# A change to a kernel

A Trainium2 kernel in raw Bass. Each change is traced through the code before it is run; then its result is given, and at the end why.

## The inputs

From the reference program:

~~~python
D_MODEL = 1024
BATCH = 1
SEQ = 512
DEPTH = 2
GRID_W = 64
CTX_LEN = 256
NORM_EPS = 1e-6
ROPE_BASE = 10000.0
N_MOD = 6
MLA_HEADS = 8
MLA_Q_LORA = 384
MLA_KV_LORA = 256
MLA_NOPE = 64
MLA_ROPE = 32
MLA_V = 64
MLA_WIDTH = MLA_HEADS * MLA_V
MLA_SCALE = (MLA_NOPE + MLA_ROPE) ** -0.5
ATTN_Q_BLOCK = 128
POOL_WINDOWS = (2, 4, 8, 16)
POOL_GROUPS = 4
POOL_GROUP_DIM = 128
POOL_WIDTH = POOL_GROUPS * POOL_GROUP_DIM
SWA_Q_HEADS = 8
SWA_KV_HEADS = 2
SWA_HEAD_DIM = 64
SWA_WINDOW = 128
SWA_BLOCK = 128
SWA_WIDTH = SWA_Q_HEADS * SWA_HEAD_DIM
SWA_SCALE = SWA_HEAD_DIM ** -0.5
N_BRANCHES = 3
IN_SPLITS = (MLA_Q_LORA, MLA_KV_LORA, MLA_ROPE, POOL_WIDTH, SWA_Q_HEADS * SWA_HEAD_DIM, SWA_KV_HEADS * SWA_HEAD_DIM, SWA_KV_HEADS * SWA_HEAD_DIM, N_BRANCHES * D_MODEL)
IN_OFFSETS = tuple(sum(IN_SPLITS[:j]) for j in range(len(IN_SPLITS) + 1))
IN_WIDTH = IN_OFFSETS[-1]
N_EXPERTS = 64
TOP_K = 8
N_GROUPS = 8
TOPK_GROUPS = 4
D_EXPERT = 256
D_SHARED = 256
~~~

The reference program's inputs, by name, type and shape:

~~~text
x: float32 [1, 512, 1024]
c: float32 [1, 1024]
ctx: float32 [1, 256, 1024]
c_ctx: float32 [1024]
w_mod: float32 [2, 1024, 6144]
b_mod: float32 [2, 6144]
g_mix: float32 [2, 1024]
g_ffn: float32 [2, 1024]
w_in: float32 [2, 1024, 5024]
g_mla_q: float32 [2, 384]
g_mla_kv: float32 [2, 256]
w_mla_uq: float32 [2, 384, 768]
w_mla_ukv: float32 [2, 256, 1024]
w_pool: float32 [2, 4, 128, 128]
pool_scale: float32 [2, 512]
swa_sink: float32 [2, 8]
w_br_mla: float32 [2, 512, 1024]
w_br_pool: float32 [2, 512, 1024]
w_br_swa: float32 [2, 512, 1024]
w_out: float32 [2, 1024, 1024]
w_router: float32 [2, 1024, 64]
router_bias: float32 [2, 64]
w_exp_gate: float32 [2, 64, 1024, 256]
w_exp_up: float32 [2, 64, 1024, 256]
w_exp_down: float32 [2, 64, 256, 1024]
w_sh_gate: float32 [2, 1024, 256]
w_sh_up: float32 [2, 1024, 256]
w_sh_down: float32 [2, 256, 1024]
g_final: float32 [1024]
~~~

## The kernel

This version passes the check below. Parts that the changes do not touch are left out, as marked.

~~~python
from contextlib import ExitStack
import concourse.bass as bass
from concourse import mybir
F32, F32R, BF16, I32 = mybir.dt.float32, mybir.dt.float32r, mybir.dt.bfloat16, mybir.dt.int32
ALU, ACT, AX = mybir.AluOpType, mybir.ActivationFunctionType, mybir.AxisListType
P = 128
D, DEPTH, SEQ, CTX = 1024, 2, 512, 256
DK = D // P
TOK = CTX + SEQ
NT, CT = TOK // P, CTX // P
EPS = 1e-6
QL, KVL, ROPE, POOLW, SWQ, SWKV = 384, 256, 32, 512, 512, 128
OFF_CQ, OFF_CKV, OFF_U, OFF_QS, OFF_KS, OFF_G = 0, 384, 672, 1184, 1696, 1952
HEADS, NOPE, VD, HD = 8, 64, 64, 64
MLA_SCALE, SWA_SCALE = (NOPE + ROPE) ** -0.5, HD ** -0.5
PIECES = 20
HALF = [2 + 2 * k for k in range(DK)]
GATE_PANELS = 3 * (D // 256)
E, DE, TOPK, GROUPS, KEEP = 64, 256, 8, 8, 4
ROUTED = 2.5
NEG = -1e30
UW = 800
UC, UL = 8, 8 + CTX + 16
MAXB = TOK // P
TABN = 120
UNROLL = 4
HROW = D + E
RING, SLOT = 3, 4096
NVEC = 73
V_B, V_GM, V_GF, V_PS, V_GQ, V_GKV = 0, 48, 56, 64, 68, 71
CONSTS = {}
# ... lines 32 to 37 left out
NCONST = _at
MASK, MASK2 = 640, 512
def active(l):
    return list(range(NT)) if l < DEPTH - 1 else list(range(CT, NT))
def max_blocks(l):
    return (len(active(l)) * P * TOPK + E * (P - 1)) // P
def max_turns(l):
    return -(-max_blocks(l) // UNROLL) * UNROLL
class Job:
    def __init__(self, kind, args, drain, slot, fill, count):
        self.kind, self.args, self.drain, self.slot, self.fill, self.count = kind, args, drain, slot, fill, count
def make_plan():
    jobs, names, panels = [], {}, []
    counts = {"act": 0, "dve": 0}
    def add(kind, *args, drain=None, panel=None):
        if drain is None:
            jobs.append(Job(kind, args, None, None, None, None))
            return
        counts[drain] += 1
        n = counts["act"] + counts["dve"]
        job = Job(kind, args, drain, (n - 1) % 3, n, counts[drain])
        jobs.append(job)
        names[(kind,) + args] = job
        for p in (panel if isinstance(panel, list) else [panel] if panel else []):
            if not panels or all(q[0] != p for q in panels):
                panels.append([p, job])
            for q in panels:
                if q[0] == p:
                    q[1] = job
    def modulation(l, p, *between):
        add("modr", l, p, drain="act", panel=("mod", l, p))
        for kind, args, kw in between:
            add(kind, *args, **kw)
        add("mod", l, p, drain="dve")
    rest = [(0, p) for p in range(4, 12)] + [(l, p) for l in range(1, DEPTH) for p in range(12)]
    def more_modulation(*between):
        if rest:
            modulation(*rest.pop(0), *between)
        else:
            for kind, args, kw in between:
                add(kind, *args, **kw)
    def attention(l, br):
        items = [(t, h) for t in active(l) for h in range(HEADS)]
        late = []
        add("S", l, br, 0, drain="act" if br == "m" else "dve")
        for i in range(len(items) + 2):
            if l == 0 and i in {"m": (3, 10, 17), "s": (16, 32)}[br]:
                more_modulation()
            if i + 1 < len(items):
                add("S", l, br, i + 1, drain="act" if br == "m" else "dve")
            if i < len(items):
                add("T", l, br, i, drain="act" if i % 2 else "dve")
            for t in late:
                add("yT", l, br, t, drain="act")
            late = []
            if 1 <= i <= len(items):
                add("PV", l, br, i - 1)
                if items[i - 1][1] == HEADS - 1:
                    late.append(items[i - 1][0])
    alt = ["act", "dve"]
    add("cvec", drain="act")
    for l in range(DEPTH):
        add("vec", l, drain="dve")
    for p in range(4):
        modulation(0, p)
    for l in range(DEPTH):
        A = active(l)
        for k in range(DK):
            add("h", l, k, drain=alt[k % 2])
        for c in range(2):
            add("ckv", l, c, drain="act", panel=("ckv", l))
        add("kr", l, drain="act", panel=("ckv", l))
        more_modulation(("rk", (l,), dict(drain="dve")))
        add("krp", l, drain="dve")
        for c in range(3):
            add("cq", l, c, drain="act", panel=("cq", l))
        more_modulation(("rq", (l,), dict(drain="dve")))
        for j in range(4):
            add("kn", l, j, drain=alt[j % 2], panel=("ukv", l))
        for t in range(NT):
            add("v", l, t, drain=alt[t % 2], panel=("ukv", l))
        more_modulation()
        for j in range(2):
            add("qr", l, j, drain="act", panel=("uq", l))
            add("qrp", l, j, drain="dve")
        for j in range(4):
            add("qn", l, j, drain=alt[j % 2], panel=("uq", l))
        attention(l, "m")
        add("ks", l, drain="act", panel=("ks", l))
        add("ksp", l, drain="dve")
        add("vs", l, drain="act", panel=("ks", l))
        for c in range(4):
            add("qs", l, c, drain="act", panel=[("qs", l), ("qs_high", l)])
            add("qsp", l, c, drain="dve")
        for c in range(4):
            add("u", l, c, drain="act", panel=("u", l))
        attention(l, "s")
        for g in range(4):
            add("pm", l, g, drain="dve", panel=("pm", l))
        for n2 in range(DK // 2):
            for b in range(3):
                jobs4 = [(k, (l, n2, b, c), dict(drain=e, panel=("merge", l, n2, b)))
                         for c in range(2) for k, e in (("g", "act"), ("b", "dve"))]
                add(jobs4[0][0], *jobs4[0][1], **jobs4[0][2])
                more_modulation(*jobs4[1:3])
                add(jobs4[3][0], *jobs4[3][1], **jobs4[3][2])
        assert not rest
        streams = (0, 1) if l < DEPTH - 1 else (0,)
        for which in ("gt1", "A2", "B2"):
            for s in streams:
                add("bc", l, which, s, drain="act")
        for i, t in enumerate(A):
            add("o", l, t, drain="dve", panel=[("wo", l, 0), ("wo", l, 1)])
            if i:
                add("f", l, A[i - 1], drain="act")
        for s in streams:
            add("bc", l, "gt2", s, drain="act")
        add("f", l, A[-1], drain="act")
        for t in A:
            add("r", l, t, drain="act", panel=("router", l))
        for i, t in enumerate(A):
            if i == len(A) - 1:
                for u in A:
                    add("pos", l, u, drain="dve")
                add("cnt", l, drain="dve")
                add("end", l, drain="dve")
                add("tab", l, drain="dve")
                add("first", l)
            add("sg", l, t, drain="dve", panel=("shgu", l))
            for u in A[i - 1:i] + (A[-1:] if i == len(A) - 1 else []):
                add("sT", l, u, drain="act")
                add("sd", l, u, drain="act", panel=("shd", l))
        add("moe", l)
    return jobs, names, panels
def build(nc, x, c, ctx, c_ctx, w_mod, b_mod, g_mix, g_ffn, w_in, g_mla_q, g_mla_kv, w_mla_uq, w_mla_ukv, w_pool,
          pool_scale, swa_sink, w_br_mla, w_br_pool, w_br_swa, w_out, w_router, router_bias, w_exp_gate, w_exp_up,
          w_exp_down, w_sh_gate, w_sh_up, w_sh_down, g_final, consts, mask, rope_mla, rope_swa, out):
    H = nc.dram_tensor("h_rows", [TOK + P, HROW], F32, kind="Internal").ap()
    ACC = [nc.dram_tensor(f"acc{i}", [TOK + P, D], F32, kind="Internal").ap() for i in range(2)]
    XS = nc.dram_tensor("x_saved", [TOK, D], F32, kind="Internal").ap()
    jobs, names, panels = make_plan()
    panel_no = {p[0]: n for n, p in enumerate(panels)}
    with ExitStack() as stack:
        def sb(name, n, dt=F32, rows=P):
            return stack.enter_context(nc.sbuf_tensor(name, [rows, n], dt))
        def sem(name):
            return stack.enter_context(nc.semaphore(name))
        start = {}
        def region(name, n):
            t = sb(name, n)
            start[name] = nc.sbuf_base - 4 * n
            return t
        XA = region("region_x", 6144)
        HT = region("region_h", 6144)
        Q = region("region_q", 6144)
        K = region("region_k", 6144)
        VY = region("region_v", 6144)
        C = region("region_c", 4608)
# ... lines 196 to 198 left out
        def cst(name, rows=P):
            a, b = CONSTS[name]
            return con[0:rows, a:b]
# ... lines 202 to 207 left out
        AB = sb("AB", DEPTH * 32)
# ... lines 209 to 226 left out
        def split_view(name, n):
            return nc.alloc_sbuf_tensor_at(f"{name}_split", [P, n], F32R, offset=start[name])[:]
# ... lines 229 to 233 left out
        def gate_weights(n):
            if n % 2 == 0:
                return [(0, Q_r[:, 3072:5120])]
            return [(0, Q_r[:, 5120:6144]), (4, C_r[:, 3072:4096])]
        XT = XA[:].rearrange("p (t d) -> p t d", t=NT)
# ... lines 239 to 244 left out
        def modrow(l, p):
            return VY[:, 4096:4608] if (l, p) < (0, 7) else C[:, 4096:4608]
        XN = Q[:].rearrange("p (t d) -> p t d", t=NT)
# ... lines 248 to 251 left out
        QT = Q[:].rearrange("p (h n) -> p h n", h=HEADS)
        KT = K[:].rearrange("p (h n) -> p h n", h=HEADS)
        V = VY[:, 0:3072].rearrange("p (t n) -> p t n", t=NT)
# ... lines 255 to 259 left out
        Y = {"m": Ym, "s": Ys}
# ... lines 261 to 263 left out
        QS = Q[:, 0:3072].rearrange("p (c n) -> p c n", c=4)
        KK = Q[:, 3072:4608].rearrange("p (c n) -> p c n", c=2)
        VS = Q[:, 4608:5376].rearrange("p (t n) -> p t n", t=NT)
        KS = Q[:, 5376:6144]
        U = K[:, 0:4 * UW].rearrange("p (c n) -> p c n", c=4)
        UT = K[:, 4 * UW:6 * UW].rearrange("p (c n) -> p c n", c=2)
        MG = K[:].rearrange("p (k n) -> p k n", k=DK)
        SG = C[:, 0:1536].rearrange("p (a n) -> p a n", a=2)
        mtmp = C[:, 1536:3072].rearrange("p (a n) -> p a n", a=2)
        BC = {("A2", 0): Q[:, 0:1024], ("A2", 1): Q[:, 1024:2048], ("B2", 0): Q[:, 2048:3072],
# ... lines 274 to 287 left out
        WSL = [K, VY]
# ... lines 289 to 291 left out
        PS = stack.enter_context(nc.psum_tensor("ps", [P, 4096], F32))
        slot = [PS[:, 1024 * i:1024 * i + 1024] for i in range(3)]
        OB = [PS[:, 3072:3584], PS[:, 3584:4096]]
# ... lines 295 to 323 left out
        L = [{n: sem(f"{n}_{l}") for n in ("wgu0", "wgu1", "wdn0", "wdn1", "gu_done", "tr_done", "hT_done", "idx_done",
# ... lines 325 to 328 left out
        def step(e, eng, ins):
            chain[e][1] += 1
            ins.then_inc(chain[e][0], 1)
            eng.wait_ge(chain[e][0], chain[e][1])
        def after(eng, *name):
            j = names[name]
            eng.wait_ge(drained[j.drain], j.count)
        def full(l, kind):
            return l < DEPTH - 1 or kind in ("ckv", "kr", "ks")
        def pview(ps, everything, rows=P):
            return ps[0:rows, :].rearrange("p (b n) -> p b n", b=2)[:, :, 0:TOK // 2] if everything else ps[0:rows, 0:SEQ]
        def sview(buf, everything):
            return buf.rearrange("p (b n) -> p b n", b=2) if everything else buf[:, CTX:TOK]
        def attn(l, br, i):
            t, h = active(l)[i // HEADS], i % HEADS
            if br == "m":
                return t, h, 0, [(0, 0, 512), (512, 512, 256)] if t >= CT else [(0, 0, CTX)]
            if t < CT:
                return t, h, 512, [(512, 0, CTX)]
            a, b = max(CT, t - 1), min(NT - 1, t + 1)
            n = (b - a + 1) * P
            return t, h, 512 - n, [(512 - n, a * P, n), (512, 0, CTX)]
        def key_tiles(l, br, i):
            return [k // P + j for _, k, n in attn(l, br, i)[3] for j in range(n // P)]
        def exp_no(l, i):
            return (HEADS * NT if l else 0) + i + 1
        def tile_no(l, br, t):
            return (2 * NT if l else 0) + (len(active(l)) if br == "s" else 0) + active(l).index(t)
        def column(l, which, s, k):
            if which in ("A1", "A2"):
                at = l * 32 + (16 if which == "A2" else 0) + 2 * k + s
                return AB[:, at:at + 1]
            at = l * 96 + 2 * (8 * {"sh1": 0, "gt1": 2, "B2": 3, "gt2": 5}[which] + k) + s
            return modT[:, at:at + 1]
        def norm_no(l, i):
            return [0, NT, 1 + NT + len(active(1))][l] + i + 1
        def roped_no(l, what):
            return 8 * l + {"k": 1, 0: 2, 1: 3, "s": 4}[what]
        def max_no(l, i):
            return (HEADS * NT if l else 0) + i + 1
        def sink_no(l, t):
            return (NT if l else 0) + active(l).index(t) + 1
        def loaded(eng, key):
            n = panel_no[key]
            per = {"merge": 2, "shgu": 2, "uq": 6, "ukv": 4, "qs_high": 0}
            loads = sum(16 * per.get(panels[i][0][0], 1) for i in range(n % RING, n + 1, RING))
            eng.wait_ge(s_panel[n % RING], loads)
            return SLOT * (n % RING)
        def split_piece(l, i):
            if i < 4:
                key, at = ("ks", l), 512 * i
            else:
                key, at = (("qs", l), 512 * (i - 4)) if i < 12 else (("u", l), 512 * (i - 12))
            at += SLOT * (panel_no[key] % RING)
            if i < 4:
                high = ring_r[:, at + 2048:at + 2560]
            elif i < 12:
                h0 = SLOT * (panel_no["qs_high", l] % RING) + 512 * (i - 4)
                high = ring_r[:, h0:h0 + 512]
            else:
                k = i - 12
                high = C_r[:, 512 + 512 * k:1024 + 512 * k] if k < 4 else VY_r[:, 512 * k - 1024:512 * k - 512]
            return key, at, high
        def split_now(kind, a):
            if kind == "S" and a[1] == "m" and 18 <= a[2] < 30:
                return [a[2] - 18]
            if kind in ("qs", "qsp"):
                return {1: [12, 13, 14], 2: [15, 16, 17], 3: [18, 19]}.get(a[1], [])
            return []
        def gate_panel(l, n2, b):
            return 3 * n2 + b
        def gate_no(n2, b, cc):
            return 6 * n2 + 2 * b + cc
        def gate_args(i):
            return i // 6, i % 6 // 2, i % 2
        def store_no(l, n):
            return 16 * ((NT // 2 if l else 0) + n // 2 + 1)
        block = stack.enter_context(nc.Block())
        def loop_end(eng):
            eng.drain().then_inc(loops_done, 1)
        @block.sync
        def _(sp):
            sp.dma_start(con[:], consts).then_inc(s_con, 16)
            sp.dma_start(vecs[0:8, :], c.rearrange("a (k p) -> (a k) p", p=P)).then_inc(s_vec, 16)
            sp.dma_start(vecs[8:16, :], c_ctx.rearrange("(k p) -> k p", p=P)).then_inc(s_vec, 16)
            def load_vectors(l):
                at = 0
                for v in (b_mod, g_mix, g_ffn, pool_scale, g_mla_q, g_mla_kv):
                    rows = v.shape[1] // P
                    sp.dma_start(layer_vecs[l][at:at + rows, :], v[l].rearrange("(k p) -> k p", p=P)).then_inc(s_vecs[l], 16)
                    at += rows
                assert at == NVEC
            load_vectors(0)
            sp.dma_start(XT[:, 0:CT, :], ctx[0].rearrange("(t p) d -> p t d", p=P)).then_inc(s_x, 16)
            sp.dma_start(XT[:, CT:NT, :], x[0].rearrange("(t p) d -> p t d", p=P)).then_inc(s_x, 16)
            def kpn(w, a, b):
                return w[:, a:b].rearrange("(k p) n -> p k n", p=P)
            def panel_parts(key):
                kind, l = key[0], key[1]
                if kind == "qs_high":
                    return []
                if kind == "mod":
                    return [(0, DK, kpn(w_mod[l], 512 * key[2], 512 * key[2] + 512))]
                if kind == "cq":
                    return [(0, DK, kpn(w_in[l], OFF_CQ, OFF_CKV))]
                if kind == "ckv":
                    return [(0, DK, kpn(w_in[l], OFF_CKV, OFF_U))]
                if kind == "qs":
                    return [(0, DK, kpn(w_in[l], OFF_QS, OFF_KS))]
                if kind == "ks":
                    return [(0, DK, kpn(w_in[l], OFF_KS, OFF_G))]
                if kind == "u":
                    return [(0, DK, kpn(w_in[l], OFF_U, OFF_QS))]
                if kind == "uq":
# ... lines 443 to 462 left out
            def load_panel(n):
                key, _ = panels[n]
                if n >= RING:
                    sp.wait_ge(filled, panels[n - RING][1].fill)
                for at, ks, src in panel_parts(key):
                    w = src.shape[2]
                    dst = ring[:, SLOT * (n % RING) + at:SLOT * (n % RING) + at + ks * w]
                    sp.dma_start(dst.rearrange("p (k n) -> p k n", k=ks), src).then_inc(s_panel[n % RING], 16)
            done = [0]
            def load_until(key):
                while done[0] <= panel_no[key]:
                    load_panel(done[0])
                    done[0] += 1
# ... lines 476 to 480 left out
            for l in range(DEPTH):
                A = active(l)
# ... lines 483 to 499 left out
                def load_gate_up(e, s):
                    for g, w in enumerate((w_exp_gate, w_exp_up)):
                        sp.dma_start(wgu[s][:, g, :, :].rearrange("p k n -> p (k n)"),
                                     w[l][bass.ds(e, 1), :, :].rearrange("e (p k) n -> (e p) (k n)", p=P))\
                            .then_inc(sl[f"wgu{s}"], 16)
                def load_down(e, s):
                    sp.dma_start(wdn[s].rearrange("p c n -> p (c n)"),
                                 w_exp_down[l][bass.ds(e, 1), :, :].rearrange("e (p c) n -> (e p) (c n)", p=P))\
                        .then_inc(sl[f"wdn{s}"], 16)
                def expert(n):
                    return sp.value_load(tab[0:1, bass.ds(n, 1)], min_val=0, max_val=E - 1)
# ... lines 511 to 542 left out
        def _(pe):
            mm = nc.tensor.matmul
            def panel(key):
                at = loaded(pe, key)
                return ring[:, at:at + SLOT]
            def chunks(buf, k, w):
                return buf[:, 0:k * w].rearrange("p (k n) -> p k n", k=k)
            def project(ps, weight, src, everything, rows=P):
                pieces = [(0, 0, TOK // 2), (512, TOK // 2, TOK // 2)] if everything else [(0, CTX, SEQ)]
                for at, tok, n in pieces:
                    for k in range(len(weight)):
                        last = mm(ps[0:rows, at:at + n], weight[k], src[k][:, tok:tok + n],
                                  start=k == 0, stop=k == len(weight) - 1)
                return last
            def project3(o, stationary, moving):
                for k, ((wh, wl), (xh, xl)) in enumerate(zip(stationary, moving)):
                    mm(o, wh, xh, start=k == 0, stop=False)
                    mm(o, wh, xl, start=False, stop=False)
                    last = mm(o, wl, xh, start=False, stop=k == len(stationary) - 1)
                return last
            def rows2(tok, n):
                return [(h_hi[:, k, tok:tok + n], h_lo[:, k, tok:tok + n]) for k in range(DK)]
            def weights2(l, what, col, n):
                i0, per = {"ks": (0, 2), "qs": (4, 1), "u": (12, 1)}[what]
                pe.wait_ge(piece_low, PIECES * l + {"ks": 4, "qs": 12, "u": 20}[what])
                out_ = []
                for k in range(DK):
                    _, at, high = split_piece(l, i0 + k // per)
                    c = 256 * (k % 2) * (per - 1) + col
                    out_.append((high[:, c:c + n], ring_r[:, at + c:at + c + n]))
                return out_
            def turn(ps, tiles):
                for at, t in tiles:
                    last = nc.tensor.transpose(ps[0:t.shape[1], at:at + t.shape[0]], t, ident[0:t.shape[0], 0:t.shape[0]])
                return last
            tiles_done = [0]
            def moe(l, part):
# ... lines 580 to 582 left out
                A = active(l)
                def slots_of(n, count):
                    pe.wait_ge(sl["oh_ready"], count)
                    for i, t in enumerate(A):
                        last = mm(m_i, oh[:, n % 2, t, :], tokb[:, 3 * t:3 * t + 3], start=i == 0, stop=i == len(A) - 1)
                    last.then_inc(sl["idx_done"], 1)
                def turn_tokens(s, gathered):
                    pe.wait_ge(sl[f"gat{s}"], gathered)
                    v = xg[:, s, 0:D].rearrange("s (p k) -> s k p", k=DK)
                    turn(m_tr, [(k * P, v[:, k, :]) for k in range(DK)]).then_inc(sl["tr_done"], 1)
                def gate_up(s, turns, n):
                    pe.wait_ge(sl[f"wgu{s}"], 32 * turns)
                    pe.wait_ge(sl["xgT_a"], n + 1)
                    pe.wait_ge(sl["xgT_b"], n + 1)
                    for k in range(DK):
                        last = mm(m_gu[s], xgT[:, s, k, :], wgu[s][:, :, k, :], start=k == 0, stop=k == DK - 1)
                    last.then_inc(sl["gu_done"], 1)
                def turn_hidden(s, n):
                    pe.wait_ge(sl["h_ready"], n + 1)
                    hv = hb[:, s, :].rearrange("s (p c) -> s c p", c=2)
                    turn(m_h, [(cc * P, hv[:, cc, :]) for cc in range(2)]).then_inc(sl["hT_done"], 1)
# ... lines 604 to 637 left out
            for job in jobs:
# ... lines 639 to 660 left out
                elif kind == "h":
# ... lines 662 to 664 left out
                    last = turn(ps, [(at, XN[:, t, k * P:k * P + P]) for at, t in tiles])
                elif kind in ("qs", "ks"):
                    l = a[0]
                    pe.wait_ge(h_low, DK * (l + 1))
# ... lines 669 to 712 left out
                elif kind == "S":
                    l, br, i = a
                    t, h, _, parts = attn(l, br, i)
                    if i == 0:
# ... lines 717 to 724 left out
                        else:
                            pe.wait_ge(kk_ready, l + 1)
                            after(pe, "vs", l)
                    if br == "m":
                        q = QT[0:96, h, t * P:t * P + P]
# ... lines 730 to 742 left out
                elif kind == "PV":
# ... lines 744 to 746 left out
                    after(pe, "T", l, br, i)
                    if h == 0 and g >= 2:
                        pe.wait_ge(o_drained, g - 1)
                    ks = key_tiles(l, br, i)
                    for j, kt in enumerate(ks):
                        v = V[:, kt, VD * h:VD * h + VD] if br == "m" else VS[:, kt, HD * (h // 4):HD * (h // 4) + HD]
                        last = mm(OB[g % 2][:, VD * h:VD * h + VD], PTb[:, i % 2, j * P:j * P + P], v,
                                  start=j == 0, stop=j == len(ks) - 1)
                    if h == HEADS - 1:
                        last.then_inc(o_full, 1)
                        tiles_done[0] += 1
                elif kind == "yT":
# ... lines 759 to 761 left out
                    last = turn(ps, [(j * P, ytok[:, g % 2, j * P:j * P + P]) for j in range(4)])
                elif kind in ("qsp", "ksp"):
                    l = a[0]
                    after(pe, kind[:2], *a)
                    src = QS[:, a[1], :] if kind == "qsp" else KS
                    last = mm(ps[:, 0:SEQ], cst("perm16"), src[:, CTX:TOK], start=True, stop=True)
                elif kind == "vs":
                    w = weights2(a[0], "ks", SWKV, SWKV)
                    for t in range(NT):
                        last = project3(ps[:, t * P:t * P + P], rows2(t * P, P), w)
# ... lines 772 to 784 left out
                elif kind in ("g", "b"):
                    l, n2, b, cc = a
                    buf = panel(("merge", l, n2, b))
                    if kind == "g":
                        i = gate_panel(l, n2, b)
                        pe.wait_ge(w_low, GATE_PANELS * l + i + 1)
                        at = SLOT * (panel_no["merge", l, n2, b] % RING) + cc * P
                        w = []
                        for k0, piece in gate_weights(i):
# ... lines 794 to 798 left out
                    else:
                        w = chunks(buf[:, 2048:3072], 4, 256)
                        src = (Ym, Yp, Ys)[b]
                        if n2 == 0 and cc == 0:
                            if b == 1:
                                after(pe, "pm", l, 3)
# ... lines 805 to 853 left out
                elif kind == "pos":
                    l, t = a
                    A = active(l)
# ... lines 857 to 859 left out
                elif kind == "cnt":
                    A = active(a[0])
# ... lines 862 to 881 left out
        def _(act):
            A_ = nc.scalar.activation
            def copy(o, i):
                return A_(o, i, ACT.Copy)
            def copy_scaled(o, i, factor):
                return A_(o, i, ACT.Copy, scale=factor)
# ... lines 888 to 891 left out
                def tokens(s, count):
                    act.wait_ge(sl["tr_done"], count)
                    copy(xgT[:, s, 0:4, :], m_tr[:, 0:512].rearrange("p (k s) -> p k s", k=4)).then_inc(sl["xgT_a"], 1)
                def silu(s, count):
                    act.wait_ge(sl["gu_done"], count)
                    A_(s1[:, s, :], m_gu[s][:, 0:DE], ACT.Silu).then_inc(sl["silu_done"], 1)
# ... lines 898 to 912 left out
            def weights_high(l, i):
                at = loaded(act, ("merge", l, i // 3, i % 3))
                if i == 0:
                    act.wait_ge(filled, names["yT", l, "s", NT - 1].fill)
                for k0, piece in gate_weights(i):
                    ins = copy(piece, ring[:, at + 256 * k0:at + 256 * k0 + piece.shape[1]])
                ins.then_inc(w_high, 1)
            for job in jobs:
# ... lines 921 to 923 left out
                last = None
                if kind == "modr" and a == (0, 0):
                    for t in range(NT):
                        act.wait_ge(s_x, 32)
# ... lines 928 to 930 left out
                    A_(rstd[:, 0:NT], ssq[:, 0:NT], ACT.Sqrt).then_inc(rstd_ready, 1)
                if kind == "pm" and a[1] == 0:
                    weights_high(l, 0)
                if mine:
# ... lines 935 to 938 left out
                elif kind == "modr":
                    last = copy(modrow(*a), ps[:, 0:512])
                elif kind == "h" and mine:
                    k = a[1]
                    if k == 0:
# ... lines 944 to 947 left out
                elif kind in ("cq", "ckv"):
                    ev = full(l, kind)
                    i = a[1] + (3 if kind == "ckv" else 0)
                    dst = cqT[:, a[1], :] if kind == "cq" else ckvT[:, a[1], :]
                    if l and kind == "ckv" and a[1] == 0:
                        act.wait_ge(s_xs, 16 * NT)
                    copy(sview(dst, ev), pview(ps, ev))
# ... lines 955 to 970 left out
                elif kind == "qrp":
# ... lines 972 to 976 left out
                    ins.then_inc(rope_copied, 1)
                elif kind in ("qn", "kn") and mine:
                    T_, ev = (QT, full(l, kind)) if kind == "qn" else (KT, True)
                    for hh in range(2):
                        last = A_(sview(T_[0:64, 2 * a[1] + hh, :], ev), pview(ps[64 * hh:64 * hh + 64, :], ev, 64), ACT.Copy,
                                  scale=-MLA_SCALE if kind == "qn" else 1.0)
                elif kind == "v" and mine:
                    last = copy(V[:, a[1], :], ps[:, 0:512])
                elif kind == "S":
# ... lines 986 to 996 left out
                    else:
                        A_(Pb[:, i % 2, 0:w], Pb[:, i % 2, 0:w], ACT.Exp, scale=-1.0, bias=nb[:, 8 * (g % 2) + h:8 * (g % 2) + h + 1],
                           accum_out=den[:, 8 * (g % 2) + h:8 * (g % 2) + h + 1]).then_inc(exp_ready, 1)
                        if h == HEADS - 1:
                            act.wait_ge(sink_sum, sink_no(l, t))
                            A_(nb[:, 16 + 8 * (g % 2):24 + 8 * (g % 2)], nb[:, 16 + 8 * (g % 2):24 + 8 * (g % 2)], ACT.Exp)\
                                .then_inc(sink_exp, 1)
                elif kind == "T" and mine:
                    n = P * len(key_tiles(l, a[1], a[2]))
                    last = copy(PTb[:, a[2] % 2, 0:n], ps[:, 0:n])
# ... lines 1007 to 1009 left out
                elif kind == "qs":
                    last = A_(sview(QS[:, a[1], :], full(l, kind)), pview(ps, full(l, kind)), ACT.Copy, scale=-SWA_SCALE)
                elif kind == "ks":
                    last = copy(sview(KS, True), pview(ps, True))
                elif kind == "ksp":
# ... lines 1015 to 1018 left out
                    ins.then_inc(kk_ready, 1)
                elif kind == "vs":
                    last = copy(VS, ps[:, 0:TOK].rearrange("p (t n) -> p t n", t=NT))
                elif kind == "u":
# ... lines 1023 to 1027 left out
                elif kind == "g":
# ... lines 1029 to 1033 left out
                    i = gate_panel(*a[:3])
                    if a[3] == 0 and i + 1 < GATE_PANELS:
                        weights_high(l, i + 1)
                elif kind == "bc":
# ... lines 1038 to 1066 left out
                        def normed(t):
                            act.wait_ge(pre_rstd, NT * l + t + 1)
                            copy_scaled(XN[:, t, :], XT[:, t, :], rstd[:, t:t + 1]).then_inc(xn_ready, 1)
# ... lines 1070 to 1085 left out
                if last is not None:
                    last.then_inc(drained["act"], 1)
                if kind == "S" and a[1] == "m" and a[2] in HALF:
                    k = HALF.index(a[2])
                    copy(h_hi[:, k, :], hT[:, k, :]).then_inc(h_high, 1)
                for i in split_now(kind, a) if kind != "qsp" else ():
                    key, at, high = split_piece(l, i)
                    loaded(act, key)
# ... lines 1094 to 1099 left out
        def _(dve):
            vec = nc.vector
            tt, ts, stt = vec.tensor_tensor, vec.tensor_scalar, vec.scalar_tensor_tensor
            def link(ins):
                step("dve", dve, ins)
            def rotate(rows, ps, tables, br, n_rows=P):
                lat, tmp = rows[:, CTX:TOK], tmp_rope[br][0:n_rows, 0:SEQ]
                tt(tmp, ps[0:n_rows, 0:SEQ], tables[0:n_rows, 1, :], ALU.mult)
                ins = tt(lat, lat, tables[0:n_rows, 0, :], ALU.mult)
                link(ins)
                return tt(lat, lat, tmp, ALU.add)
            def weights_low(l, i):
                at = SLOT * (panel_no["merge", l, i // 3, i % 3] % RING)
                dve.wait_ge(w_high, GATE_PANELS * l + i + 1)
                for k0, piece in gate_weights(i):
                    a, b = at + 256 * k0, at + 256 * k0 + piece.shape[1]
                    ins = tt(ring_r[:, a:b], ring[:, a:b], piece, ALU.subtract)
                ins.then_inc(w_low, 1)
            def inv_mean(out_, in_, n):
                link(ts(out_, in_, 1.0 / n, EPS, ALU.mult, ALU.add))
                return vec.reciprocal(out_, out_)
# ... lines 1121 to 1156 left out
            def moe(l, part):
                sl = L[l]
                A = active(l)
                a0 = A[0]
                n_blocks = dve.value_load(tab[0:1, 2 * TABN:2 * TABN + 1], min_val=1, max_val=max_blocks(l))
                def one_hot(n, s):
                    e = dve.value_load(tab[0:1, bass.ds(n, 1)], min_val=0, max_val=E - 1)
                    b = dve.value_load(tab[0:1, bass.ds(n + TABN, 1)], min_val=0, max_val=MAXB - 1)
                    a, _ = CONSTS["slot1"]
                    slots = con[:, bass.ds(a + b * P, P)].unsqueeze(1).broadcast_to([P, len(A), P])
                    rows = posm[:, a0 * E:NT * E].rearrange("p (t e) -> p t e", e=E)[:, :, bass.ds(e, 1)]
                    tt(oh[:, s, a0:NT, :], slots, rows.broadcast_to([P, len(A), P]), ALU.is_equal)\
                        .then_inc(sl["oh_ready"], 1)
                    return e
                def take_index(count, i4):
                    dve.wait_ge(sl["idx_done"], count)
                    vec.tensor_copy(pcol[:], m_i).then_inc(sl["idx_copied"], 1)
                    dve.wait_ge(sl["idx_copied"], count)
                    stt(idxf[:, 0:1], pcol[:, 2:3], cst("negdummy"), pcol[:, 0:1], ALU.mult, ALU.add)\
                        .then_inc(sl["idx_low"], 1)
                    dve.wait_ge(sl["idx_low"], count)
                    stt(idx[:, i4:i4 + 1], idxf[:, 0:1], cst("dummy"), pcol[:, 1:2], ALU.add, ALU.add)\
                        .then_inc(sl["idx_ready"], 1)
                def tokens(s, count):
                    dve.wait_ge(sl["tr_done"], count)
                    vec.tensor_copy(xgT[:, s, 4:8, :], m_tr[:, 512:1024].rearrange("p (k s) -> p k s", k=4))\
                        .then_inc(sl["xgT_b"], 1)
                def hidden(s, n):
                    e = dve.value_load(tab[0:1, bass.ds(n, 1)], min_val=0, max_val=E - 1)
                    dve.wait_ge(sl["silu_done"], n + 1)
                    stt(hb[:, s, :], s1[:, s, :], xg[:, s, bass.ds(e + D, 1)], m_gu[s][:, DE:2 * DE],
                        ALU.mult, ALU.mult).then_inc(sl["h_ready"], 1)
                def turned_hidden(s, n):
                    dve.wait_ge(sl["hT_done"], n + 1)
                    vec.tensor_copy(hTb[:, s, :], m_h).then_inc(sl["hT_ev"], 1)
# ... lines 1192 to 1214 left out
                            with dve.If(n <= n_blocks):
                                dve.wait_ge(sl["dn_done"], n)
                                dve.wait_ge(sl[f"scat{1 - s}"], 16 * (UNROLL // 2 * m + r // 2 + 1))
                                vec.tensor_copy(yb[:, 1 - s, 512:1024], m_y[:, 512:1024]).then_inc(sl["y_b"], 1)
                            with dve.If(n < n_blocks):
                                turned_hidden(s, n)
                                one_hot(n + 3, 1 - s)
            def combine(l):
                A = active(l)
                def finish(i):
                    t = A[i]
                    if l < DEPTH - 1:
                        dve.wait_ge(pre_ssq, NT * l + i + 1)
                        inv_mean(ssq[:, t:t + 1], ssq[:, t:t + 1], D).then_inc(pre_var, 1)
                        return
                    dve.wait_ge(ssq_ready, norm_no(l + 1, i))
                    inv_mean(ssq[:, t:t + 1], ssq[:, t:t + 1], D).then_inc(var_ready, 1)
                    dve.wait_ge(s_gfin, 16)
                    dve.wait_ge(rstd_ready, norm_no(l + 1, i))
                    stt(XT[:, t, :], XT[:, t, :], rstd[:, t:t + 1], BC["A2", 0], ALU.mult, ALU.mult)\
                        .then_inc(fin_ready, 1)
                for i, t in enumerate(A):
                    a = comb[i]
                    dve.wait_ge(summed, i + 1 + (NT if l else 0))
                    link(tt(a[:, 0, :], a[:, 0, :], BC["gt2", 0 if t >= CT else 1], ALU.mult))
                    tt(XT[:, t, :], XT[:, t, :], a[:, 0, :], ALU.add).then_inc(combined, 1)
                    if i:
                        finish(i - 1)
                finish(len(A) - 1)
            vec.memset(cT[:], 0.0).then_inc(cT_zero, 1)
            dve.wait_ge(s_con, 16)
            vec.tensor_copy(onesb[:], cst("ones"))
            vec.tensor_copy(trib[:], cst("tri"))
            vec.tensor_copy(tokb[:], cst("tokid"))
            vec.memset(zero[:], 0.0).then_inc(s_zero, 1)
            for job in jobs:
                kind, a, ps = job.kind, job.args, slot[job.slot] if job.drain else None
                mine = job.drain == "dve"
                l = a[0] if a else 0
                last = None
                if kind == "mod" and a == (0, 0):
                    dve.wait_ge(ssq_ready, norm_no(l, 0))
                    inv_mean(ssq[:, 0:NT], ssq[:, 0:NT], D).then_inc(var_ready, 1)
                    dve.wait_ge(rstd_ready, norm_no(l, 0))
                    for t in range(NT):
                        ts(XN[:, t, :], XT[:, t, :], rstd[:, t:t + 1], None, ALU.mult).then_inc(xn_ready, 1)
                if kind == "g" and a[1:] == (0, 0, 0):
                    weights_low(l, 0)
                if mine:
                    dve.wait_ge(filled, job.fill)
                if kind == "h" and a == (0, 1):
                    dve.wait_ge(s_mask, 16)
                    dve.wait_ge(sink_neg, 1)
                    vec.tensor_copy(masks[:], mask_in)
                if kind == "vec":
                    last = vec.tensor_copy(vecT[:, l * NVEC:l * NVEC + NVEC], ps[:, 0:NVEC])
                elif kind == "mod":
                    if a[1] == 0:
                        after(dve, "vec", l)
                    at = l * 96 + 8 * a[1]
                    b4 = vecT[:, l * NVEC + V_B + 4 * a[1]:l * NVEC + V_B + 4 * a[1] + 4]
                    last = tt(modT[:, at:at + 8].rearrange("p (j s) -> p j s", s=2),
                              ps[:, 0:8].rearrange("p (j s) -> p j s", s=2), b4.unsqueeze(2).broadcast_to([P, 4, 2]), ALU.add)
                    if a[1] in (3, 11):
                        last.then_inc(drained["dve"], 1)
                        last = None
                        dve.wait_ge(drained["dve"], job.count)
                        i, g, m = (0, V_GM, 1) if a[1] == 3 else (1, V_GF, 4)
                        gain = vecT[:, l * NVEC + g:l * NVEC + g + DK].unsqueeze(2).broadcast_to([P, DK, 2])
                        ins = stt(AB[:, l * 32 + 16 * i:l * 32 + 16 * i + 16].rearrange("p (k s) -> p k s", s=2),
                                  modT[:, l * 96 + 16 * m:l * 96 + 16 * m + 16].rearrange("p (k s) -> p k s", s=2),
                                  1.0, gain, ALU.add, ALU.mult)
                        ins.then_inc(setup_dve, 1)
                elif kind == "h" and mine:
                    k = a[1]
                    if k == 1:
                        dve.wait_ge(setup_dve, 2 * l + 1)
                    for at, tok, n, s in ((0, CTX, SEQ, 0), (512, 0, CTX, 1)):
                        last = ts(hT[:, k, tok:tok + n], ps[:, at:at + n], column(l, "A1", s, k), column(l, "sh1", s, k),
                                  ALU.mult, ALU.add)
                elif kind in ("rq", "rk"):
                    i = int(kind == "rk")
                    ev = full(l, kind) or bool(i)
                    v = sview(rb[:, i, :], ev)
                    ts(v, pview(ps, ev), 1.0 / (KVL if i else QL), EPS, ALU.mult, ALU.add).then_inc(drained["dve"], 1)
                    dve.wait_ge(drained["dve"], job.count)
                    vec.reciprocal(v, v).then_inc(rms_rec, 1)
                    dve.wait_ge(rms_sqrt, 2 * l + 2 - i)
                    n, buf, g0 = (2, ckvT, V_GKV) if i else (3, cqT, V_GQ)
                    for k in range(n):
                        y = sview(buf[:, k, :], ev)
                        ins = stt(y, y, vecT[:, l * NVEC + g0 + k:l * NVEC + g0 + k + 1], v, ALU.mult, ALU.mult)
                    ins.then_inc(cn_ready, 1)
# ... lines 1308 to 1311 left out
                elif kind == "qrp":
                    rotate(qr[:, a[1], :], ps, cs_m, "m").then_inc(roped, 1)
                    dve.wait_ge(roped, roped_no(l, a[1]))
                elif kind in ("qsp", "ksp"):
                    if kind == "ksp":
                        dve.wait_ge(s_css, 16 * (l + 1))
                    rotate(QS[:, a[1], :] if kind == "qsp" else KS, ps, cs_s, "s").then_inc(roped, 1)
                    dve.wait_ge(roped, 8 * l + (5 + a[1] if kind == "qsp" else 4))
                elif kind in ("qn", "kn") and mine:
                    T_, ev = (QT, full(l, kind)) if kind == "qn" else (KT, True)
                    for hh in range(2):
                        last = ts(sview(T_[0:64, 2 * a[1] + hh, :], ev), pview(ps[64 * hh:64 * hh + 64, :], ev, 64),
                                  -MLA_SCALE if kind == "qn" else 1.0, None, ALU.mult)
                elif kind == "v" and mine:
                    last = vec.tensor_copy(V[:, a[1], :], ps[:, 0:512])
                elif kind == "S":
# ... lines 1328 to 1335 left out
                    else:
# ... lines 1337 to 1345 left out
                        if h == HEADS - 1:
                            dve.wait_ge(drained["dve"], job.count)
                            tt(nb[:, 16 + 8 * (g % 2):24 + 8 * (g % 2)], nb[:, 8 * (g % 2):8 * (g % 2) + 8],
                               sink[:, 2 * l * HEADS:(2 * l + 1) * HEADS], ALU.add).then_inc(sink_sum, 1)
                elif kind == "T" and mine:
                    n = P * len(key_tiles(l, a[1], a[2]))
                    last = vec.tensor_copy(PTb[:, a[2] % 2, 0:n], ps[:, 0:n])
                elif kind == "PV" and a[2] % HEADS == HEADS - 1:
                    _, br, i = a
                    t = attn(l, br, i)[0]
# ... lines 1356 to 1370 left out
                elif kind == "b":
                    _, n2, b, cc = a
                    i = gate_no(n2, b, cc)
                    after(dve, "g", *a)
                    ev = full(l, kind)
                    gate, mrow = sview(SG[:, i % 2, :], ev), sview(MG[:, 2 * n2 + cc, :], ev)
                    if b == 0:
                        last = tt(mrow, gate, pview(ps, ev), ALU.mult)
# ... lines 1379 to 1382 left out
                    i = gate_panel(*a[:3])
                    if cc == 0 and i + 1 < GATE_PANELS:
                        last.then_inc(drained["dve"], 1)
                        last = None
# ... lines 1387 to 1446 left out
                if last is not None:
                    last.then_inc(drained["dve"], 1)
                elif kind in ("krp", "qrp", "qsp", "ksp"):
                    dve.sem_inc(drained["dve"], 1)
                if kind == "T" and a[1] == "m" and a[2] in HALF:
                    k = HALF.index(a[2])
                    dve.wait_ge(h_high, DK * l + k + 1)
                    tt(h_lo[:, k, :], hT[:, k, :], h_hi[:, k, :], ALU.subtract).then_inc(h_low, 1)
                for i in split_now("S" if kind == "T" else kind, a) if kind in ("T", "qsp") else ():
                    _, at, high = split_piece(l, i)
                    dve.wait_ge(piece_high, PIECES * l + i + 1)
# ... lines 1458 to 1462 left out
            def link(ins):
                step("pool", pool, ins)
# ... lines 1465 to 1520 left out
                def gather(s, i4, count):
                    pool.wait_ge(sl["idx_ready"], count)
                    pool.sem_inc(turns, 1)
                    pool.indirect_dma_start(xg[:, s, :], None, H, bass.IndirectOffsetOnAxis(ap=idx[:, i4:i4 + 1], axis=0))\
                        .then_inc(sl[f"gat{s}"], 16)
                def add_block(s, i4, k, before):
                    pool.wait_ge(sl["y_a"], k + 2)
                    pool.wait_ge(sl["y_b"], k + 2)
                    pool.wait_ge(sl[f"scat{s}"], 16 * (before + 1))
                    pool.sem_inc(turns, 1)
                    pool.indirect_dma_start(ACC[s], bass.IndirectOffsetOnAxis(ap=idx[:, i4:i4 + 1], axis=0),
                                            yb[:, s, :], None, compute_op=ALU.add).then_inc(sl[f"scat{s}"], 16)
# ... lines 1533 to 1568 left out
    def put(name, v):
        a, b = CONSTS[name]
        con[:, a:b] = v
# ... lines 1572 to 1595 left out
    def rope(dim):
        n = dim // 4
        t = np.arange(SEQ)
        inv = np.float32(10000.0) ** (-np.arange(n, dtype=np.float32) / np.float32(n))
        table = np.zeros((P, 2, SEQ), np.float32)
        for p in range(P):
            part, f = p % dim // n, p % n
            pos = (t // 64 if part < 2 else t % 64).astype(np.float32)
            ang = pos * inv[f]
            table[p, 0] = np.cos(ang)
            table[p, 1] = np.sin(ang) * (-1 if part % 2 == 0 else 1)
        return table
    return {"consts": con, "mask": mask.astype(np.float32), "rope_mla": rope(ROPE), "rope_swa": rope(HD)}
_INS = ['x', 'c', 'ctx', 'c_ctx', 'w_mod', 'b_mod', 'g_mix', 'g_ffn', 'w_in', 'g_mla_q', 'g_mla_kv', 'w_mla_uq',
        'w_mla_ukv', 'w_pool', 'pool_scale', 'swa_sink', 'w_br_mla', 'w_br_pool', 'w_br_swa', 'w_out', 'w_router',
        'router_bias', 'w_exp_gate', 'w_exp_up', 'w_exp_down', 'w_sh_gate', 'w_sh_up', 'w_sh_down', 'g_final']
def kernel(**inputs):
# ... lines 1613 to 1617 left out
    for name, a in [(n, inputs[n]) for n in _INS] + list(constants().items()):
        a = np.ascontiguousarray(a)
        arrays[f"in_{name}"] = a
        args.append(nc.dram_tensor(f"in_{name}", a.shape, mybir.dt.from_np(a.dtype), kind="ExternalInput").ap())
    args.append(nc.dram_tensor("out_0", (1, SEQ, D), F32, kind="ExternalOutput").ap())
# ... lines 1623 to 1626 left out
~~~

## The check

Each version is built for the chip and then run in the instruction-level simulator with its race detector on. The run must end, and the outputs must be finite and agree with the reference within bounds. A version can fail by a data race, a semaphore race, a deadlock, NaN or inf, wrong values, a read of memory that it has not written, or a refusal by the build. The simulator fills memory that was never written with NaN and refuses most reads of bytes that still belong to an earlier tile. The race detector takes semaphore waits and drains, with what follows from them, as order. Queue order serves between TensorE's matmuls and transposes, except in the row-tile case below; on another engine it does not order a compute instruction's write after an earlier compute instruction's read, whatever the distance. It also counts as data races, when nothing orders them, two engines on one PSUM bank and 32-partition quadrant, reads included; two matmuls from different row tiles of one tiling mode into one bank and quadrant; and two Pool instructions in which different Q7 cores both read or both write the same 16 partitions, the cores being counted from each operand's start partition. A wait on an engine's compute instruction covers its earlier compute instructions. Most reads of SBUF or PSUM bytes last written under another tensor's name are refused, padding included.

## Change 1, to the kernel above

~~~diff
--- before.py
+++ after.py
@@ -124,12 +124,15 @@
             add("qn", l, j, drain=alt[j % 2], panel=("uq", l))
         attention(l, "m")
         add("ks", l, drain="act", panel=("ks", l))
+        add("vs", l, drain="act", panel=("ks", l))
         add("ksp", l, drain="dve")
-        add("vs", l, drain="act", panel=("ks", l))
         for c in range(4):
             add("qs", l, c, drain="act", panel=[("qs", l), ("qs_high", l)])
-            add("qsp", l, c, drain="dve")
-        for c in range(4):
+            if c:
+                add("qsp", l, c - 1, drain="dve")
+        add("u", l, 0, drain="act", panel=("u", l))
+        add("qsp", l, 3, drain="dve")
+        for c in range(1, 4):
             add("u", l, c, drain="act", panel=("u", l))
         attention(l, "s")
         for g in range(4):
@@ -138,6 +141,8 @@
             for b in range(3):
                 jobs4 = [(k, (l, n2, b, c), dict(drain=e, panel=("merge", l, n2, b)))
                          for c in range(2) for k, e in (("g", "act"), ("b", "dve"))]
+                if n2 == b == 0:
+                    jobs4 = [jobs4[i] for i in (1, 0, 3, 2)]
                 add(jobs4[0][0], *jobs4[0][1], **jobs4[0][2])
                 more_modulation(*jobs4[1:3])
                 add(jobs4[3][0], *jobs4[3][1], **jobs4[3][2])
@@ -393,7 +398,7 @@
             if kind == "S" and a[1] == "m" and 18 <= a[2] < 30:
                 return [a[2] - 18]
             if kind in ("qs", "qsp"):
-                return {1: [12, 13, 14], 2: [15, 16, 17], 3: [18, 19]}.get(a[1], [])
+                return {1: [12, 13, 14, 15], 2: [16, 17, 18, 19]}.get(a[1], [])
             return []
         def gate_panel(l, n2, b):
             return 3 * n2 + b
~~~

### Trace

1. Hunks.
- Hunk 1 (`make_plan`): `vs` moves ahead of `ksp`; each `qsp` lags its `qs` by one; `u` 0 comes before `qsp` 3. Touches PSUM slots `(n - 1) % 3`, the `drained` counts and the panel fills of `ks`, `qs_high`, `u`.
- Hunk 2: for `n2 == b == 0`, the four merge jobs become b c0, g c0, b c1, g c1. Touches the order of `g`/`b` on PE, ACT and DVE, and `w_high`, `w_low`, `drained`.
- Hunk 3 (`split_now`): pieces 12-15 at index 1, 16-19 at index 2, none at 3. Touches `piece_high`, `piece_low`, C_r, VY_r and ring_r.

2. Hunk 1, `ks`/`vs`/`ksp`. Can `ksp` lose its producer? PE runs `after(pe, kind[:2], *a)`, so it waits for the ACT drain of `ks`, which is still earlier in the list. `vs` needs `piece_low` at 20l + 4, raised during the `S`/`T` jobs 18-29 of MLA attention. The `ks` panel's last job is `vs` both before and after. PE reads no more `ks` weights in `ksp`, which uses `perm16`. That part is ordered.

3. Hunks 1 and 3 together, around `u` 0. The list reads qs0, qs1, qsp0, qs2, qsp1, qs3, qsp2, u0, qsp3, u1. PE at u0 executes `pe.wait_ge(piece_low, PIECES * l + ... 20)`. Who raises the last of those? ACT copies high parts 12-15 after `qs` 1 and 16-19 after `qs` 2; DVE subtracts after `qsp` 1 and `qsp` 2. PE issues `qsp` 2 before u0, so DVE can finish it and reach 20l + 20 while PE waits. With the old table, pieces 18 and 19 would have hung on `qsp` 3, behind u0; the new table closes that.

4. Where do the earlier pieces land? Piece 15 has k = 3 and goes to C_r[2048:2560], now one job sooner. Pieces 16-19 go to VY_r[1024:3072], the V bytes. Last readers of V are the MLA `PV` matmuls; ACT has waited on `filled` for `qs` 2, a later PE job, and matmuls complete in program order. For the `C` bytes, the lines naming their earlier tenants are left out, but `qs` 1 already follows all of attention "m" on PE. The `u` panel loads once the panel three before it, `ks`, is filled at `vs`, so `loaded(act, key)` can be met. No fault shows here.

5. The merge swap, first trip, l = 0. `names` is complete before `build`, so a forward `after` is accepted. DVE reaches b (0,0,0,0) first. It waits for `filled` at that job, then executes `after(dve, "g", *a)`, which needs the ACT drain of g (0,0,0,0). Can that drain occur?

6. ACT drains g only after PE fills it. PE at g executes `pe.wait_ge(w_low, GATE_PANELS * l + i + 1)`, here 12*0 + 0 + 1 = 1. The increment of `w_low` is in `weights_low`. Its call for panel 0 is `if kind == "g" and a[1:] == (0, 0, 0): weights_low(l, 0)`, in the DVE loop at the `g` job. In the new list that `g` follows the `b` in which DVE is parked. The other printed path sits in the `b` branch under `cc == 0 and i + 1 < GATE_PANELS`, after the same `after` wait, and serves panel i + 1. So `w_low` stays 0.

7. Does the ACT side offer a way out? `weights_high(l, 0)` runs at `pm` 0 and raises `w_high` to 1, which only permits the DVE subtraction. ACT then waits for `filled` of g. The cycle is: DVE on ACT's drain of g, ACT on PE's fill of g, PE on DVE's `w_low`. `more_modulation` only brackets the middle pair with `modr` and `mod`, and places no `weights_low` call before b.

8. The second pair: b (0,0,0,1) would similarly wait for a later g c1, but panel 0's `w_low` would by then be raised. That wait alone could resolve; it is never reached. Panels with n2 or b nonzero keep g before b.

9. Weighing. The reshuffled SWA jobs look ordered by `piece_low`, `after` and the slot waits, with some slot and C lines unseen. The merge swap closes a three-engine cycle at l = 0 on every schedule, with no dependence on timing. The forecast is a hang at the first gate panel of layer 0.

Verdict before the run: it deadlocks (chance of passing: 2 in 100).

### Result

The version deadlocked.

~~~text
DeadlockException: Deadlock detected!
simulate(): machine quiescent with 48 timeline(s) still parked — deadlock:
  core 0 I-10009: parked on SemWait { wait: SyncWait { sync_type: semaphore, id: 108, ant_name: Some("filled"), wait_mode: sem_ge_imm, wait_value: Some(288), wait_reg: None }, receive_overhead_ns: 8 }
  core 0 I-11776: parked on SemWait { wait: SyncWait { sync_type: semaphore, id: 109, ant_name: Some("drained_act"), wait_mode: sem_ge_imm, wait_value: Some(152), wait_reg: None }, receive_overhead_ns: 7 }
  core 0 I-134: parked on SemWait { wait: SyncWait { sync_type: semaphore, id: 108, ant_name: Some("filled"), wait_mode: sem_ge_imm, wait_value: Some(291), wait_reg: None }, receive_overhead_ns: 0 }
  core 0 I-14695: parked on SemWait { wait: SyncWait { sync_type: semaphore, id: 145, ant_name: Some("f_ready"), wait_mode: sem_ge_imm, wait_value: Some(1), wait_reg: None }, receive_overhead_ns: 8 }
[cut]
~~~

## Trying a fix

Steps 6 and 7 found this cycle. ACT's `filled` 288 is g (0,0,0,0), whose ACT drain is the `drained_act` 152 that DVE awaits in b; 291 is g (0,0,0,1), gating SP's panel reuse. The message is cut. `weights_low(l, 0)` must precede b's waits.

~~~diff
--- before.py
+++ after.py
@@ -1264,5 +1264,5 @@
                     for t in range(NT):
                         ts(XN[:, t, :], XT[:, t, :], rstd[:, t:t + 1], None, ALU.mult).then_inc(xn_ready, 1)
-                if kind == "g" and a[1:] == (0, 0, 0):
+                if kind == "b" and a[1:] == (0, 0, 0):
                     weights_low(l, 0)
                 if mine:
~~~

DVE now subtracts panel 0 before it waits in b (0,0,0,0), needing only the `w_high` that ACT raises at `pm` 0. PE can then fill g, ACT drain it, and b finish. The slots allow this: 286, 288 and 291 use 0, 2 and 2, and 289 reuses 0 after b c0. Panel 1 keeps its order. The remaining risk is a left-out wait at g or b, or a race hidden in layer 1. Chance of passing: 87 in 100.

The patched version passed the check.

The patched version passed in the simulator; it was not run on a chip. The patch cures the cycle and gives up no part of the change. "must precede b's waits" is too wide: only `after(dve, "g", *a)` closes the cycle, since b's own `filled` does not need `w_low`. Naming ACT for `filled` 288 rests on left-out lines. The SWA hunks were run only together with the merge swap.

## Why change 1 failed

The deciding rule comes from the code: on an in-order engine, an increment that a wait depends on through other engines has to come before that wait in the engine's own list. Before the change `g` stood ahead of `b`, so DVE reached `weights_low(l, 0)` first. A chip would hang too; the Trainium skill's "Debugging Trainium Hangs" lists unsatisfiable semaphore waits as a cause.

The trace in hindsight. Steps 5 to 7 decided it, and they hold. One aside in step 5 is inexact: `make_plan()` is called inside `build`, so `names` is complete before the engine blocks are written, not before `build`; the forward `after` is accepted all the same. Step 1 wrongly counts the panel fill of `u` among those touched: it is the fill of the panel's last job, `u` 3, which is 175 in layer 0 both before and after the change. Step 6 read the second `weights_low` path from its printed condition only; its call is left out. Step 4 left the earlier tenants of `C` open, and step 9 some slot lines. The patched version keeps the SWA reorder and the new `split_now` table, so its run settles those doubts for the check, and step 8's second pair as well: `b` c1 still precedes `g` c1 there and the run ends.

To carry over. When a job list is reordered, check for each engine every side action keyed to a job's kind, such as `weights_low` at `g`, and confirm that it still runs before the first wait that depends on it through other engines.
